# A change to a kernel

A Trainium2 kernel in Tile. Each change is traced through the code before it is run; then its result is given, and at the end why.

## The inputs

From the reference program:

~~~python
D_MODEL = 1024
BATCH = 1
SEQ = 512
DEPTH = 2
F32 = jnp.float32
N_BRANCHES = 4
BRANCH_WIDTH = 512
NORM_EPS = 1e-6
CHUNK = 64
GLA_HEADS = 4
GLA_DK = 64
GLA_DV = BRANCH_WIDTH // GLA_HEADS
GLA_KEY = GLA_HEADS * GLA_DK
GLA_RANK = 16
GLA_GATE_TEMP = 16.0
RET_HEADS = 4
RET_DK = 64
RET_DV = BRANCH_WIDTH // RET_HEADS
RET_KEY = RET_HEADS * RET_DK
ROPE_BASE = 10000.0
LRU_BLOCKS = 8
LRU_BLOCK_DIM = BRANCH_WIDTH // LRU_BLOCKS
CONV_WIDTH = 4
LRU_C = 8.0
S5_GROUP = 16
S5_GROUPS = BRANCH_WIDTH // S5_GROUP
S5_STATE = 64
S5_BLOCK = 128
IN_SIZES = (GLA_KEY, GLA_KEY, BRANCH_WIDTH, GLA_RANK, BRANCH_WIDTH,
            RET_KEY, RET_KEY, BRANCH_WIDTH, BRANCH_WIDTH,
            BRANCH_WIDTH, BRANCH_WIDTH,
            BRANCH_WIDTH, BRANCH_WIDTH)
IN_COLS = sum(IN_SIZES)
kernel_name = 'hybrid_gla_retnet_rglru_s5_gated_merge'
~~~

The reference program's inputs, by name, type and shape:

~~~text
x: float32 [1, 512, 1024]
norm_gain: float32 [2, 1024]
w_in: float32 [2, 1024, 5136]
gla_w_lr: float32 [2, 16, 256]
gla_b_lr: float32 [2, 256]
gla_norm_gain: float32 [2, 512]
ret_norm_gain: float32 [2, 512]
ret_norm_bias: float32 [2, 512]
lru_conv_w: float32 [2, 4, 512]
lru_conv_b: float32 [2, 512]
lru_w_a: float32 [2, 8, 64, 64]
lru_b_a: float32 [2, 512]
lru_w_x: float32 [2, 8, 64, 64]
lru_b_x: float32 [2, 512]
lru_lambda: float32 [2, 512]
s5_a_re: float32 [2, 32, 64]
s5_a_im: float32 [2, 32, 64]
s5_b_re: float32 [2, 32, 64, 16]
s5_b_im: float32 [2, 32, 64, 16]
s5_c_re: float32 [2, 32, 16, 64]
s5_c_im: float32 [2, 32, 16, 64]
s5_d: float32 [2, 512]
s5_log_dt: float32 [2, 32]
s5_glu_w: float32 [2, 512, 512]
s5_glu_b: float32 [2, 512]
w_merge_gate: float32 [2, 4, 1024, 1024]
w_branch: float32 [2, 4, 512, 1024]
w_out: float32 [2, 1024, 1024]
final_norm_gain: float32 [1024]
~~~

## The kernel

This version passes the check below. Parts that the changes do not touch are left out, as marked.

~~~python
from contextlib import ExitStack
from math import factorial as fac
import numpy as np
import concourse.bacc as bacc
import concourse.bass as bass
import concourse.tile as tile
from concourse import mybir
from concourse.bass_utils import run_bass_kernel_spmd
F32 = mybir.dt.float32
F32R = mybir.dt.float32r
I32 = mybir.dt.int32
AF = mybir.ActivationFunctionType
ALU = mybir.AluOpType
ADD, SUB, MUL = ALU.add, ALU.subtract, ALU.mult
AX = mybir.AxisListType
DEPTH, T, D, W = 2, 512, 1024, 512
P, NT, KD, KW = 128, 4, 8, 4
EPS = 1e-6
HEADS, DK, DV = 4, 64, 128
GROUPS = 32
NE = 8
# ... lines 22 to 28 left out
def chunk_plan():
# ... lines 30 to 46 left out
    def merge(b):
        for m in range(8):
            plan.append(("c", f"g{b}", m * 128))
            if m % 2 == 1:
                plan.append(("b", f"b{b}", (m - 1) * 128))
    win("gv", "t")
    win("gg", "c")
    win("gq", "c")
    win("gk", "c")
    win("su", "c")
# ... lines 57 to 66 left out
    plan.append(("b", "glu", 0))
    plan.append(("b", "glu", 256))
# ... lines 69 to 86 left out
def hybrid_kernel(tc, x, wch, wgv, pcols, wlr, lrubd, s5a, s5bc, s5d, gains, ident_d, smask_d, rmask_d, rope_d,
                  gtab_d, perm_d, out, dbg=None):
    nc = tc.nc
    act, dve, pool, pe, sp = nc.scalar, nc.vector, nc.gpsimd, nc.tensor, nc.sync
    es = ExitStack()
    cp = es.enter_context(tc.tile_pool(name="const", bufs=1))
# ... lines 93 to 97 left out
    dp = es.enter_context(tc.tile_pool(name="dram", bufs=1, space=bass.MemoryType.DRAM))
    es.enter_context(tc.manual_schedule(engines={mybir.EngineType.PE}))
    uid = [0]
    def nm(s):
        uid[0] += 1
        return f"{s}_{uid[0]}"
# ... lines 104 to 107 left out
    def one(tag, shape, dt=F32, bufs=1):
        return sm.tile(list(shape), dt, tag=tag, name=nm(tag), bufs=bufs)
# ... lines 110 to 113 left out
    def pss(shape=(P, 512)):
        return pp.tile(list(shape), F32, tag="ps", name=nm("ps"))
    def const(shape, dt=F32):
        return cp.tile(list(shape), dt, name=nm("c"))
    def dump(name, ap):
        if dbg is not None and name in dbg:
# ... lines 120 to 126 stand in the diff
        sp.dma_start(t, src[tt * P:(tt + 1) * P, :])
        return t
    def load_gain(i):
        t = big("S4", [P, D])
        sp.dma_start(t, gains[i:i + 1, :].to_broadcast([P, D]))
        return t
    neghalf = const([P, 4])
    dve.memset(neghalf, -0.5)
    ebase = const([P, 36])
    dve.memset(ebase, float(np.float32(np.e)))
    one_col = const([P, 1])
    dve.memset(one_col, 1.0)
    warm = const([P, 1])
    act.activation(warm, one_col, AF.Exp)
    sgn = const([P, 2])
    dve.memset(sgn[:64, 0:1], -1.0)
    dve.memset(sgn[64:, 0:1], 1.0)
    dve.memset(sgn[:64, 1:2], 1.0)
    dve.memset(sgn[64:, 1:2], -1.0)
    gcol = const([P, 2])
    for h in range(HEADS):
        dve.memset(gcol[64 * (h % 2):64 * (h % 2) + 64, h // 2:h // 2 + 1], float(GAMMA[h] ** 64))
# ... lines 149 to 162 stand in the diff
        def add(self, gen, wait=0):
            g = [self.now + wait, gen]
            self.gens.append(g)
            return g
        def _step(self, g):
            try:
                g[0] = self.now + (next(g[1]) or 1)
# ... lines 170 to 184 left out
    queue = [(l, j) for l in range(DEPTH) for j in range(NCH)]
# ... lines 186 to 188 left out
    def emit_raw():
# ... lines 190 to 192 left out
        sp.dma_start(raw, wch[l, j] if j > 1 else wgv[l, j])
        raws[nxt[0]] = raw
        nxt[0] += 1
    def emit_split(i):
        raw = raws.pop(i)
        hi = wp.tile(list(raw.shape), F32R, tag="hi", name=nm("hi"), bufs=WB)
        lo = wp.tile(list(raw.shape), F32R, tag="lo", name=nm("lo"), bufs=WB)
        act.activation(hi, raw, AF.Copy)
# ... lines 201 to 211 left out
    def get_weight(kind, mat):
# ... lines 213 to 218 left out
        return ready.pop((l, j))
    def mm3(ps, parts, per=2):
        n = len(parts)
        for i, (lh, ll, rh, rl) in enumerate(parts):
# ... lines 223 to 227 left out
    def split(dst_h, dst_l, src, scale=None):
        if scale is None:
            act.activation(dst_h, src, AF.Copy)
            dve.tensor_tensor(dst_l, src, dst_h.bitcast(F32), SUB)
# ... lines 232 to 236 left out
        dve.tensor_scalar(ms, ss, scale, EPS, op0=MUL, op1=ADD)
# ... lines 238 to 255 left out
    def turn_to_u(hg, tt, uh, ul):
        for j in range(2):
# ... lines 258 to 260 left out
            src = ps.rearrange("p (k t) -> p k t", k=4)
# ... lines 262 to 268 left out
    def proj_t(evac, mat="in", n=256, before=None):
# ... lines 270 to 273 left out
        per = 512 // n
        for tp in range(NT // per):
# ... lines 276 to 278 left out
            for j in range(per):
                ts = slice((per * tp + j) * P, (per * tp + j + 1) * P)
# ... lines 281 to 283 left out
    def proj_w(evac, mat, xh, xl, between=None, sets=((0, 1), (2, 3))):
        ws = []
        for tts in sets:
            ps = {}
            for kq in range(4):
                if kq == len(ws):
                    ws.append([w.rearrange("p (k c) -> p k c", k=2) for w in get_weight("w", mat)])
                for tt in tts:
                    ts = slice(tt * P, (tt + 1) * P)
# ... lines 293 to 307 left out
        act.activation(t, ps, AF.Tanh, scale=0.5)
        dve.scalar_tensor_tensor(dst, t, 1.0, ps, op0=ADD, op1=MUL)
    def s5_params(l, pc):
# ... lines 311 to 320 left out
        step, el = ev[:, :32], ev[:, 32:36]
        q = one("q64", [P, 6, 4])
        d, wv, w2, pv, mx = q[:, 0], q[:, 1], q[:, 2], q[:, 3], q[:, 4]
# ... lines 324 to 330 left out
        dve.scalar_tensor_tensor(pv, pv, 1.0, wv, op0=ADD, op1=MUL)
# ... lines 332 to 338 left out
        mag, th, n, r, z, ps_, pc_, sn, cs, abr, abi, t0, den, fre, fim, t1 = (w[:, i] for i in range(16))
# ... lines 340 to 387 left out
        ca = one("s5ca", [P, 2, 5, G])
        va = one("s5va", [P, 2, 4, G])
# ... lines 390 to 400 left out
        for tau in range(4):
            k = 3 - tau
            dve.tensor_copy(va[:, 0, tau], ca[:, 0, k])
            dve.tensor_scalar(va[:, 1, tau], ca[:, 1, k], sgn[:, 0:1], None, op0=MUL)
        dve.tensor_scalar(ca[:, 0], ca[:, 0], sgn[:, 1:2], None, op0=MUL)
        bt = one("s5bt", [P, 2, G, 16])
        at = one("s5at", [P, 2, G, 8])
        c4, sg4 = wx[:, 0], wx[:, 1]
        double(sn, cs, sg4, c4)
        double(sg4, c4, sn, cs)
        dve.tensor_scalar(sg4, sn, sgn[:, 1:2], None, op0=MUL)
        dve.tensor_copy(c4, cs)
        tmp = [one(t, [P, G, 8]) for t in ("sw", "r1", "gt", "cos")]
        def grow(tab, m, c, s):
            b = lambda a: a[:, :, None].to_broadcast([P, G, m])
# ... lines 416 to 422 left out
        for tab, nlev in ((bt, 4), (at, 3)):
            pool.memset(tab[:, 0, :, 0:1], 1.0)
            pool.memset(tab[:, 1, :, 0:1], 0.0)
            for lev in range(nlev):
                grow(tab, 1 << lev, c4, sg4)
                double(sg4, c4, sn, cs)
                dve.tensor_copy(sg4, sn)
                dve.tensor_copy(c4, cs)
        return dict(f=pt, ca=ca, va=va, bt=bt, at=at, spl=spl)
    def s5_scan(l, par, uc, sd, gap):
        st = {}
        def u_of(e):
            return uc[e // 4][:, 2 * (e % 4):2 * (e % 4) + 2]
        def prep(e):
            g0 = 4 * e
            bc = one("bc", [P, 4, 4, 16], bufs=2)
            sp.dma_start(bc, s5bc[l, e])
            Pq, Qq, CP, CQ = (bc[:, i] for i in range(4))
            bb = one("bb", [P, 4, 4, 16])
            def fb(i):
                return par["f"][:, i, g0:g0 + 4, None].to_broadcast([P, 4, 16])
            for dst, a, b, fi in ((0, Pq, Qq, 1), (1, Qq, Pq, 2)):
                pool.tensor_tensor(bb[:, dst], a, fb(0), MUL)
                pool.tensor_tensor(bb[:, 2], b, fb(fi), MUL)
                pool.tensor_tensor(bb[:, dst], bb[:, dst], bb[:, 2], ADD)
            Bb, Bs = bb[:, 0], bb[:, 1]
            va, ca = par["va"], par["ca"]
            x1, x2 = one("x1", [P, 4, 4, 16]), one("x2", [P, 4, 4, 16])
            vc = lambda i: va[:, i, :, g0:g0 + 4].rearrange("p k g -> p g k")[:, :, :, None].to_broadcast([P, 4, 4, 16])
# ... lines 452 to 461 stand in the diff
            pool.tensor_tensor(x1, ce(CP), cc(0), MUL)
            pool.tensor_tensor(x2, ce(CQ), cc(1), MUL)
            pool.tensor_tensor(cazs[e % 3], x1, x2, SUB)
        def angles(e):
            g0 = 4 * e
            cos, sin = one("cos", [P, 4, 8, 16]), one("sin", [P, 4, 8, 16])
            m1 = one("kt", [P, 4, 8, 16])
            ab = lambda i: par["at"][:, i, g0:g0 + 4, :, None].to_broadcast([P, 4, 8, 16])
            bb2 = lambda i: par["bt"][:, i, g0:g0 + 4, None, :].to_broadcast([P, 4, 8, 16])
            pool.tensor_tensor(cos, ab(0), bb2(0), MUL)
            pool.tensor_tensor(m1, ab(1), bb2(1), MUL)
            pool.tensor_tensor(cos, cos, m1, SUB)
            pool.tensor_tensor(sin, ab(0), bb2(1), MUL)
            pool.tensor_tensor(m1, ab(1), bb2(0), MUL)
            pool.tensor_tensor(sin, sin, m1, ADD)
# ... lines 477 to 517 stand in the diff
            gt = one("gt", [P, 4, P])
            for g in range(4):
                dve.tensor_tensor_scan(gt[:, g], par["f"][:, 3, g0 + g:g0 + g + 1].to_broadcast([P, P]), r1[:, g],
                                       0.0, MUL, ADD)
            yield 4
            sw = one("sw", [P, 4, P])
            pin(act.activation(sw[:64], gt[64:], AF.Copy))
            pin(act.activation(sw[64:], gt[:64], AF.Copy))
            hp = one("r1", [P, 4, P])
            dve.tensor_tensor(gt, gt, cos, MUL)
            pool.tensor_tensor(sw, sw, sin, MUL)
# ... lines 529 to 545 stand in the diff
                act.activation(w2, y, AF.Square)
                pool.tensor_scalar(w2, w2, 0.044715, 1.0, op0=MUL, op1=ADD)
                pool.tensor_tensor(w2, w2, y, MUL)
                yield
                act.activation(w2, w2, AF.Tanh, scale=float(np.sqrt(2 / np.pi)))
                dve.scalar_tensor_tensor(y, w2, 1.0, y, op0=ADD, op1=MUL)
        for i in range(NE + 2):
            if i < NE:
                prep(i)
# ... lines 555 to 565 stand in the diff
            if 1 <= i <= NE:
                yield from scan(i - 1)
            yield 2
            next(gelu, None)
    def attention(q, k, kt, v, S, decay, mask, norm, final, gap):
        def scores(t, R):
            for hp in range(2):
                for par in range(2):
                    for c in range(2):
                        cs = slice((2 * t + c) * 64, (2 * t + c) * 64 + 64)
                        pe.matmul(R[par][64 * c:64 * c + 64, hp * 64:hp * 64 + 64], k(64 * par, hp, cs),
# ... lines 577 to 585 stand in the diff
                    for n in ns:
                        r, h = slice(64 * (n % 2), 64 * (n % 2) + 64), 2 * hp + par
                        pe.matmul(R[n % 2][64 * par:64 * par + 64, P + hp * DV:P + hp * DV + DV],
                                  kt[r, n // 2, h * 64:(h + 1) * 64], v[r, n // 2, h * DV:(h + 1) * DV],
                                  start=True, stop=True)
        def update(n, R):
            src = R[n % 2][:, P:3 * P].rearrange("p (a b) -> p a b", a=2)
            if n == 0:
                dve.tensor_copy(S[:, 1], src)
                return
# ... lines 596 to 640 stand in the diff
    uh, ul = big("uh", [P, KD, T], F32R), big("ul", [P, KD, T], F32R)
    ident = const([P, P])
    sp.dma_start(ident, ident_d)
    ht = [load_h(x, 0)]
    gain = load_gain(0)
    emit_raw()
    ht.append(load_h(x, 1))
# ... lines 648 to 650 left out
    for tt in range(NT):
# ... lines 652 to 658 left out
        firsts.append((hg, ss))
# ... lines 660 to 665 left out
    smask = const([P, 64], I32)
    sp.dma_start(smask, smask_d)
    rmask = const([P, 2, 2, 64])
    sp.dma_start(rmask, rmask_d)
    sp.dma_start(perm, perm_d)
    rope = const([P, 2, NT, 64])
    sp.dma_start(rope, rope_d)
    gtab = const([P, 2, HEADS])
    sp.dma_start(gtab, gtab_d)
    def layer_params(l):
        pc = one("pc", [P, NPC], bufs=2)
        sp.dma_start(pc, pcols[l])
        hc = one("hc", [P, 6, 4], bufs=2)
        for i, name in enumerate(("ggain", "rgain", "rbias", "ba", "bx", "gb")):
            pool.tensor_scalar(hc[:, i], pc[:, PC[name][0]:PC[name][0] + 4], 0.5, None, op0=MUL)
        wr = one("kt", [48, 256])
        sp.dma_start(wr, wlr[l])
        wl = one("wlr", [48, 256], F32R)
        act.activation(wl, wr, AF.Copy)
        dve.tensor_tensor(wl[32:], wr[32:], wl[32:].bitcast(F32), SUB)
        sd = one("sd", [P, 16])
        sp.dma_start(sd, s5d[l])
        return pc, hc, wl, sd
    lp = layer_params(0)
    s5p = s5_params(0, lp[0])
    for l in range(DEPTH):
        pc, hc, wlr_sb, sd = lp
        col = lambda name, i: pc[:, PC[name][0] + i:PC[name][0] + i + 1]
        v = big("v8", [P, NT, W])
        lt = one("lt", [P, NT, 48], F32R)
        def evac_gv(tt, ps):
            act.activation(v[:, tt, :256], ps[:, :256], AF.Copy)
            g = ps[:, None, 256:].to_broadcast([P, 2, 16])
            l3 = lt[:, tt].rearrange("p (a r) -> p a r", a=3)
            act.activation(l3[:, 0::2], g, AF.Copy)
# ... lines 701 to 705 left out
        dec = one("dec", [P, 2, 8])
        def gla_decay():
            yield 1
            plr = pss()
            for tt in range(NT):
                pe.transpose(plr[:48, tt * P:(tt + 1) * P], lt[:, tt].bitcast(F32), ident)
            lr = s2([48, T], F32R)
            act.activation(lr, plr[:48], AF.Copy)
            yield 2
            for hp in range(2):
                z = pss()
                pe.matmul(z, wlr_sb[:, hp * P:(hp + 1) * P], lr, start=True, stop=True)
                act.activation(E[:, 1, hp], z, AF.Abs, bias=col("blr", hp))
                dve.tensor_scalar(E[:, 0, hp], z, col("blr", hp), 0.0, op0=ADD, op1=ALU.min)
            act.activation(E[:, 1], E[:, 1], AF.Exp, scale=-1.0)
            act.activation(E[:, 1], E[:, 1], AF.Ln, bias=one_col)
# ... lines 722 to 725 left out
            act.activation(E[:, 0], cum, AF.Exp, scale=1.0 / 16)
            act.activation(E[:, 1], cum, AF.Exp, scale=-1.0 / 16)
            for hp in range(2):
                dve.tensor_copy(dec[:, hp], E[:, 0, hp, 63::64])
                cv = cum[:, hp].rearrange("p (n c) -> p n c", c=64)
                pool.tensor_tensor(kt_[:, hp].rearrange("p (n c) -> p n c", c=64),
                                   cv[:, :, 63:64].to_broadcast([P, 8, 64]), cv, SUB)
            act.activation(kt_, kt_, AF.Exp, scale=1.0 / 16)
        gd = bg.add(gla_decay())
        proj_t(lambda tp, ps: act.activation(v[:, 2 * tp:2 * tp + 2, 256:], ps, AF.Copy))
        sil = big("sil8", [P, 4, T])
        for m in range(4):
            silu2(sil[:, m], proj_c())
        bg.finish(gd)
        for hp in range(2):
            ps = proj_c()
            dve.scalar_tensor_tensor(E[:, 0, hp], ps, DK ** -0.5, E[:, 0, hp], op0=MUL, op1=MUL)
        for hp in range(2):
# ... lines 744 to 747 left out
        S = big("S4", [P, 4, 2, DV])
        def gla_core(E=E, kt_=kt_, v=v, sil=sil, oh=oh, ol=ol, S=S, dec=dec, hc=hc):
            kt = one("kt", [P, NT, 256])
            for t2 in range(2):
                pt = pss([P, 2, 2, P])
                for j in range(2):
                    for hp in range(2):
                        tt = 2 * t2 + j
# ... lines 756 to 763 stand in the diff
                    act.activation(sq[:, par], po[par], AF.Square)
                ss = tiny([P, 2, 2])
                dve.tensor_reduce(ss, sq, axis=AX.X, op=ADD)
                r = rstd_of(ss.rearrange("p a b -> p (a b)"), HEADS, 1.0 / DV).rearrange("p (a b) -> p a b", a=2)
                on = s2([P, 2, 2, DV])
# ... lines 769 to 779 stand in the diff
        gg_ = bg.add(gla_core(), 3)
        uc = [big(f"uc{i}", [P, 8, P]) for i in range(2)]
        for i in range(2):
# ... lines 783 to 792 stand in the diff
            t0 = 4 * (m % 2)
            wbd = one("wbd", [P, 2, P])
            sp.dma_start(wbd, lrubd[l, :, m::4])
            wbh, wbl = one("wbh", [P, 2, P], F32R), one("wbl", [P, 2, P], F32R)
            split(wbh, wbl, wbd)
# ... lines 798 to 800 left out
            act.activation(xc, ps, AF.Identity, scale=cw(3), bias=col("cb", m))
# ... lines 802 to 804 left out
            yield 9
            def gate(i):
                g = psm()
                for n, (a, b) in enumerate(((wbh, xh), (wbh, xl), (wbl, xh))):
# ... lines 809 to 812 left out
            act.activation(tr, pa, AF.Tanh, scale=0.5, bias=hc[:, 3, m:m + 1])
            yield 1
# ... lines 815 to 817 left out
            act.activation(gl, px, AF.Tanh, scale=0.5, bias=hc[:, 4, m:m + 1])
            act.activation(tl, tr, AF.Tanh, scale=spl[:, 0, m:m + 1], bias=spl[:, 0, m:m + 1])
            act.activation(rl, tr, AF.Exp, scale=spl[:, 2, m:m + 1], bias=spl[:, 2, m:m + 1])
# ... lines 821 to 830 left out
            dve.scalar_tensor_tensor(of[:, m], xc, 0.5, of[:, m], op0=MUL, op1=MUL)
        lbs = []
        for m in range(4):
# ... lines 834 to 836 left out
            lbs.append(bg.add(lru_block(m, ps, ofl)))
# ... lines 838 to 840 left out
        s5g = bg.add(s5_scan(l, s5p, uc, sd, 16), 1)
        acc = [None] * KD
        def split_o(of):
            oh, ol = big("oh", [P, KW, T], F32R), big("ol", [P, KW, T], F32R)
            for k in range(KW):
                split(oh[:, k], ol[:, k], of[:, k])
            return oh, ol
        def merge(b, oh, ol, first, finish=None, of=None):
            bw, ts = None, []
            for m in range(KD):
                if m % 2 == 0:
                    for j in range(2):
                        gps = proj_c(f"g{b}")
                        if m == j == 0 and of is not None:
                            oh, ol = split_o(of)
                        ts.append(s2())
                        act.activation(ts[-1], gps, AF.Tanh, scale=0.5)
                    bw = [w.rearrange("p (m k c) -> p m k c", m=2, k=KW) for w in get_weight("b", f"b{b}")]
                t = ts[m]
                ps = psm()
                mm3(ps, [(bw[0][:, m % 2, k], bw[1][:, m % 2, k], oh[:, k], ol[:, k]) for k in range(KW)])
                if first:
# ... lines 863 to 871 left out
        krot, qrot = big("c4b", [P, NT, 256]), big("c4a", [P, NT, 256])
        rT = big("e8", [P, 4, T])
        u_hi, u_lo = (lambda k, ts, t=t: t[:, k, ts] for t in (uh, ul))
        def rotate(tt, ps):
            xg = s2([P, 2, HEADS, 64])
            dve.tensor_tensor(xg, ps.rearrange("p (a h d) -> p a h d", a=2, h=HEADS),
                              gtab[:, :, :, None].to_broadcast([P, 2, HEADS, 64]), MUL)
            m1 = s2([P, 2 * HEADS, 2, 32])
# ... lines 880 to 882 left out
            for hf in range(2):
                pool.tensor_tensor(m1[:, :, hf], xv[:, :, 1 - hf],
                                   s[:, hf][:, None, :].to_broadcast([P, 2 * HEADS, 32]), MUL)
            dve.tensor_tensor(xv, xv, c[:, None].to_broadcast([P, 2 * HEADS, 2, 32]), MUL)
            xf = xg.rearrange("p a h d -> p a (h d)")
            mf = m1.rearrange("p (a h) s d -> p a (h s d)", a=2)
            for a, dst in ((1, krot), (0, qrot)):
                dve.tensor_tensor(dst[:, tt], xf[:, a], mf[:, a], ADD)
            def turn():
                yield 14
                pt = pss([P, 4, P])
                for i in range(4):
                    src = (qrot, krot)[i // 2]
                    pe.transpose(pt[:, i], src[:, tt, (i % 2) * P:(i % 2 + 1) * P], ident)
                act.activation(rT[:, :, tt * P:(tt + 1) * P], pt, AF.Copy)
            bg.add(turn())
        proj_w(rotate, "in", u_hi, u_lo)
        rv = big("v8", [P, NT, W])
        proj_w(lambda tt, ps: act.activation(rv[:, tt], ps, AF.Copy), "in", u_hi, u_lo)
        silt = big("sil8", [P, 4, T])
# ... lines 903 to 910 stand in the diff
                    dve.bn_stats(bs[:, h], po[h % 2][:, h // 2])
                    dve.bn_aggr(mv[:, h], bs[:, h])
                r = rstd_of(mv[:, :, 1], HEADS, 1.0)
                on = s2([P, HEADS, DV])
                for h in range(HEADS):
# ... lines 916 to 926 stand in the diff
        rstate = {}
        def start_ret():
            yield 8
            rstate["S"] = big("S4", [P, 4, 2, DV])
            rstate["of"] = big("of8", [P, KW, T])
            yield from ret_core(rstate["S"], rstate["of"])
        dump(f"o_lru{l}", ofl)
        rg = bg.add(start_ret())
        merge(2, None, None, False, of=ofl)
        bg.finish(rg)
        dump(f"o_ret{l}", rstate["of"])
        merge(1, None, None, False, of=rstate["of"])
        sils = [None] * 4
# ... lines 940 to 951 stand in the diff
        for m in range(4):
            split(yh[:, m], yl[:, m], y5n[:, m])
            silu2(of5[:, m], proj_c())
        yhf, ylf = (t.rearrange("p c n t -> p c (n t)") for t in (yh, yl))
        gw = None
        for m in range(4):
# ... lines 958 to 962 left out
            act.activation(t, ps, AF.Tanh, scale=0.25, bias=hc[:, 5, m:m + 1])
# ... lines 964 to 967 left out
        if l < DEPTH - 1:
# ... lines 969 to 971 left out
        def finish(m, t):
            if m % 4 == 0:
                mh.append(big(("v8", "e8")[m // 4], [P, 4, T], F32R))
                ml.append(big(("sil8", "of8")[m // 4], [P, 4, T], F32R))
            dve.tensor_tensor(t, t, acc[m], ADD)
            split(mh[m // 4][:, m % 4], ml[m // 4][:, m % 4], t, scale=0.5)
        mh, ml = [], []
        merge(3, None, None, False, finish, of=of5)
        hsrc = x if l == 0 else h_dram
        ht = [load_h(hsrc, tt) for tt in range(NT)]
        gain = load_gain(l + 1)
        sst = [sum_tile(2) for _ in range(NT)]
        hgs = [hg_tiles(tt) for tt in range(NT)]
        last = l == DEPTH - 1
        if not last:
            uh, ul = big("uh", [P, KD, T], F32R), big("ul", [P, KD, T], F32R)
        for j in range(2):
            cs = slice(j * 512, (j + 1) * 512)
            def evac(tt, ps, j=j, cs=cs):
                dve.tensor_tensor(ht[tt][:, cs], ps, ht[tt][:, cs], ADD)
                sumsq(sst[tt][:, j:j + 1], ht[tt][:, cs])
                (dve if j else pool).tensor_tensor(hgs[tt][j], ht[tt][:, cs], gain[:, cs], MUL)
# ... lines 994 to 996 left out
                if not last:
                    sp.dma_start(h_dram[tt * P:(tt + 1) * P, :], ht[tt])
                    return
                for i in range(2):
                    sp.dma_start(out[tt * P:(tt + 1) * P, i * 512:(i + 1) * 512], hgs[tt][i])
            def between(tt, j=j):
# ... lines 1003 to 1006 left out
            proj_w(evac, "out", lambda k, ts: mh[k // 4][:, k % 4, ts], lambda k, ts: ml[k // 4][:, k % 4, ts], between,
                   sets=((0, 1), (2,), (3,)) if j else ((0, 1), (2, 3)))
        def before(tt, hgs=hgs, uh=uh, ul=ul):
# ... lines 1010 to 1012 left out
def shape_tables():
    i = np.arange(P)
    ident = np.eye(P, dtype=np.float32)
    j, q = i[:, None], i[None, :]
    smask = ((j % 64) <= i[None, :64]).astype(np.int32)
    g = np.array(GAMMA)
    rmask = np.where(((j % 64) <= i[None, :64])[:, None, :], (g ** -64.0)[None, :, None], 0.0)
    rmask = rmask.reshape(P, 2, 2, 64).transpose(0, 2, 1, 3)
    rmask = np.ascontiguousarray(rmask).astype(np.float32)
    half = 32
    inv = (np.float32(10000.0) ** (-np.arange(half, dtype=np.float32) / np.float32(half))).astype(np.float32)
    ang = (np.arange(T, dtype=np.float32)[:, None] * inv[None, :]).astype(np.float32).astype(np.float64)
    c, s = np.cos(ang), np.sin(ang)
# ... lines 1026 to 1033 stand in the diff
    a = {k: np.asarray(v) for k, v in inp.items()}
    wch = np.empty((DEPTH, NCH, P, 1024), np.float32)
    for l in range(DEPTH):
        mats = {"in": a["w_in"][l], "out": a["w_out"][l], "glu": a["s5_glu_w"][l]}
        for b in range(4):
            mats[f"g{b}"] = a["w_merge_gate"][l, b]
            mats[f"b{b}"] = a["w_branch"][l, b]
        for j, e in enumerate(PLAN):
            M = mats[e[1]]
            c0 = e[2]
            if e[0] == "c":
                t = M[:, c0:c0 + 128].reshape(8, P, 128).transpose(1, 0, 2)
            elif e[0] == "w":
                t = M[e[3] * 256:(e[3] + 1) * 256, c0:c0 + 512].reshape(2, P, 512).transpose(1, 0, 2)
            elif e[0] == "t":
                t = M[e[3] * 512:(e[3] + 1) * 512, c0:c0 + 256].reshape(4, P, 256).transpose(1, 0, 2)
            else:
                t = M[:, c0:c0 + 256].reshape(4, P, 2, 128).transpose(1, 2, 0, 3)
            wch[l, j] = t.reshape(P, 1024)
    o, s = OFF["glr"]
    glr = a["w_in"][:, :, o:o + s].reshape(DEPTH, 2, 4, P, 16).transpose(0, 1, 3, 2, 4)
    wgv = np.concatenate([wch[:, :2].reshape(DEPTH, 2, P, 4, 256), glr], 4).reshape(DEPTH, 2, P, 1088)
    wlr = np.concatenate([a["gla_w_lr"]] * 3, 1)
    pc = np.empty((DEPTH, P, NPC), np.float32)
    for name, key in (("blr", "gla_b_lr"), ("ggain", "gla_norm_gain"), ("rgain", "ret_norm_gain"),
# ... lines 1059 to 1061 left out
        pc[:, :, o:o + s] = a[key].reshape(DEPTH, s, P).transpose(0, 2, 1)
    o, s = PC["cw"]
    pc[:, :, o:o + s] = a["lru_conv_w"].reshape(DEPTH, 4, 4, P).transpose(0, 3, 2, 1).reshape(DEPTH, P, 16)
    bd = np.zeros((DEPTH, P, 8, P), np.float32)
    for i, key in enumerate(("lru_w_a", "lru_w_x")):
# ... lines 1067 to 1069 left out
    s5a = np.empty((DEPTH, P, 3, GROUPS), np.float32)
    for h in range(2):
        r = slice(64 * h, 64 * h + 64)
        s5a[:, r, 0] = a["s5_a_re"].transpose(0, 2, 1)
        s5a[:, r, 1] = a["s5_a_im"].transpose(0, 2, 1)
        s5a[:, r, 2] = a["s5_log_dt"][:, None, :]
    br, bi = (a[k].transpose(0, 2, 1, 3) for k in ("s5_b_re", "s5_b_im"))
# ... lines 1077 to 1083 stand in the diff
            "wlr": wlr, "lrubd": bd, "s5a": s5a, "s5bc": s5bc, "s5d": np.ascontiguousarray(s5d), "gains": gains,
            "ident": ident, "smask": smask, "rmask": rmask, "rope": rope, "gtab": gtab, "perm": perm}
def kernel(**inputs):
    ins = layouts(inputs)
    nc = bacc.Bacc("TRN2", target_bir_lowering=False, num_devices=1, dynamic_dma_scratch_size=1024)
    arrays, args = {}, []
    for name, arr in ins.items():
        arrays[f"in_{name}"] = arr
        args.append(nc.dram_tensor(f"in_{name}", arr.shape, mybir.dt.from_np(arr.dtype), kind="ExternalInput").ap())
    args.append(nc.dram_tensor("out_0", (T, D), F32, kind="ExternalOutput").ap())
# ... lines 1094 to 1096 left out
    return np.ascontiguousarray(r.results[0]["out_0"]).reshape(1, T, D)
~~~

## The check

Each version is built for the chip and then run in the instruction-level simulator with its race detector on. The run must end, and the outputs must be finite and agree with the reference within bounds. A version can fail by a data race, a semaphore race, a deadlock, NaN or inf, wrong values, a read of memory that it has not written, or a refusal by the build. The simulator fills memory that was never written with NaN and refuses most reads of bytes that still belong to an earlier tile. Tile gives a tile its slot at its first write; tiles of one tag take their slots in the order in which the code first writes them, while other ready work may be reordered; a deadlock over slots is found when the kernel is built.

## Change 1, to the kernel above

~~~diff
--- before.py
+++ after.py
@@ -120,7 +120,12 @@
             sp.dma_start(dbg[name], ap)
     def pin(ins):
         return tc.keep_in_program_order(ins)
+    def behind(ins, earlier):
+        tc.add_manual_dep(ins.ins, earlier.ins.name, mybir.DependencyInfo(mybir.DependencyClass.Sync,
+                                                                  mybir.DependencyReason.DATA), reason="bank")
     h_dram = dp.tile([T, D], F32, name="h_dram")
+    su_dram = [dp.tile([P, 2, 4, P], F32, name=f"su_dram{i}") for i in range(2)]
+    y_dram = [dp.tile([P, 8, P], F32, name=f"y_dram{i}") for i in range(2)]
     HTAG = ("c4a", "c4b", "uc0", "uc1")
     def load_h(src, tt):
         t = big(HTAG[tt], [P, D])
@@ -149,14 +154,12 @@
     resetm = const([P, 8, 64], mybir.dt.bfloat16)
     pool.memset(resetm, 1.0)
     pool.memset(resetm[:, :, 0:1], 0.0)
-    sczero = const([P, 2, 2, P])
-    vz = const([P, 2, 4, 2, 16])
-    vz3 = const([P, 4, 4, 2, 16])
+    sczero = const([P, 2, 2, 64])
+    pool.memset(sczero, 0.0)
+    vz, vz3 = const([P, 4, 4, 16]), const([P, 4, 4, 16])
     cazs = [const([P, 4, 5, 16]) for _ in range(3)]
-    perm = const([P, P + 2])
-    tzs = [const([P, 2, P]) for _ in range(2)]
-    for t in (sczero, vz3, *tzs):
-        pool.memset(t, 0.0)
+    perm = const([P, 64 + 4])
+    tzs = [const([P, 2, 64]) for _ in range(2)]
     class Bg:
         def __init__(self):
             self.now, self.gens = 0, []
@@ -452,10 +455,9 @@
             ve = lambda t: t[:, :, None, :].to_broadcast([P, 4, 4, 16])
             pool.tensor_tensor(x1, ve(Bb), vc(0), MUL)
             pool.tensor_tensor(x2, ve(Bs), vc(1), MUL)
-            for gg in range(2):
-                pool.tensor_tensor(vz[:, :, :, gg], x1[:, gg::2], x2[:, gg::2], ADD)
-                b3 = lambda t: t[:, gg::2, 3][:, :, None].to_broadcast([P, 2, 4, 16])
-                pool.tensor_tensor(vz3[:, gg::2, :, gg], b3(x1), b3(x2), ADD)
+            pool.tensor_tensor(vz, x1, x2, ADD)
+            b3 = lambda t: t[:, :, 3, None, :].to_broadcast([P, 4, 4, 16])
+            pool.tensor_tensor(vz3, b3(x1), b3(x2), ADD)
             x1, x2 = one("x1", [P, 4, 5, 16]), one("x2", [P, 4, 5, 16])
             cc = lambda i: ca[:, i, :, g0:g0 + 4].rearrange("p k g -> p g k")[:, :, :, None].to_broadcast([P, 4, 5, 16])
             ce = lambda t: t[:, :, None, :].to_broadcast([P, 4, 5, 16])
@@ -477,41 +479,58 @@
             st["cos"] = cos.rearrange("p g a b -> p g (a b)")
             st["sin"] = sin.rearrange("p g a b -> p g (a b)")
         def taps(e):
-            pv = pss([P, 2, P])
+            pv = pss()
+            pk = pv[:, 2 * P:3 * P].rearrange("p (a b) -> p a b", a=2)
+            pv = pv[:, :2 * P].rearrange("p (a b) -> p a b", a=2)
             for pr in range(2):
-                pe.transpose(pv[:, pr], vz[:, pr].rearrange("p a b c -> p (a b c)"), ident)
-            pk = pss([P, 4, 64])
-            for g in range(4):
-                pe.matmul(pk[:, g], vz3[:, g].rearrange("p a b c -> p (a b c)"), cazs[e % 3][:, g, 0:4],
-                          start=True, stop=True)
+                pe.transpose(pv[:, pr], vz[:, 2 * pr:2 * pr + 2].rearrange("p a b c -> p (a b c)"), ident)
             st["taps"] = pv, pk
+        def lags(e):
+            pk = st["taps"][1]
+            for pr in range(2):
+                for gg in range(2):
+                    g = 2 * pr + gg
+                    pe.matmul(pk[64 * gg:64 * gg + 64, pr], vz3[:, g].rearrange("p a b -> p (a b)"),
+                              cazs[e % 3][:, g, 0:4], start=False, stop=True, skip_group_check=True)
         def factors(e):
             pv, pk = st.pop("taps")
-            vt = one("vt", [P, 4, P])
-            for gg in range(2):
-                act.activation(vt[:, gg::2], pv, AF.Copy, scale=perm[:, P + gg:P + gg + 1])
+            vt = one("vt", [P, 2, P])
+            act.activation(vt, pv, AF.Copy)
             st["vt", e] = vt
             tz = tzs[e % 2]
-            tzv = tz.rearrange("p r (g c) -> p (r g) c", g=2)
-            for j in range(4):
-                act.activation(tzv[32 * j:32 * j + 32, :, 16 * j:64], pk[32 * j:32 * j + 32, :, 0:64 - 16 * j],
-                               AF.Copy)
+            step = lambda j: perm[:, 64 + j:65 + j]
+            act.activation(tz, pk, AF.Copy, scale=step(0))
+            for j in range(1, 4):
+                dve.scalar_tensor_tensor(tz[:, :, 16 * j:], pk[:, :, :64 - 16 * j], step(j), tz[:, :, 16 * j:],
+                                         op0=MUL, op1=ADD)
             for pr in range(2):
                 i = 2 * e + pr
-                dve.scalar_tensor_tensor(tz[:, pr], perm[:, :P], sd[:, i:i + 1], tz[:, pr], op0=MUL, op1=ADD)
+                dve.scalar_tensor_tensor(tz[:, pr], perm[:, :64], sd[:, i:i + 1], tz[:, pr], op0=MUL, op1=ADD)
         def states(e):
             u2, vt = u_of(e), st.pop(("vt", e))
-            pst = pss([P, 4, P])
-            for g in range(4):
-                pe.matmul(pst[:, g], vt[:, g], u2[:, g // 2], start=True, stop=True)
-            st["pst"] = pst
+            for pr in range(2):
+                for gg in range(2):
+                    r = slice(64 * gg, 64 * gg + 64)
+                    for c in range(2):
+                        pe.matmul(st["bank"][gg][64 * c:64 * c + 64, pr * P:pr * P + P],
+                                  vt[r, pr, 64 * c:64 * c + 64], u2[r, pr], start=pr == 0, stop=True,
+                                  skip_group_check=True)
+            st["pst"] = [b[:, :2 * P].rearrange("p (a b) -> p a b", a=2) for b in st["bank"]]
+        def direct(e, alone):
+            u2, tz = u_of(e), tzs[e % 2]
+            for pr in range(2):
+                for gg in range(2):
+                    r = slice(64 * gg, 64 * gg + 64)
+                    pe.matmul(st["bank"][gg][r, (2 + pr) * P:(3 + pr) * P], tz[r, pr], u2[r, pr],
+                              start=alone and pr == 0, stop=False, skip_group_check=True)
         def scan(e):
             g0, pst, cos, sin = 4 * e, st.pop("pst"), st["cos"], st["sin"]
             sw = one("sw", [P, 4, P])
-            act.activation(sw[:64], pst[64:], AF.Copy)
-            act.activation(sw[64:], pst[:64], AF.Copy)
             r1 = one("r1", [P, 4, P])
-            dve.tensor_tensor(r1, pst, cos, MUL)
+            for gg in range(2):
+                act.activation(sw[:64, gg::2], pst[gg][64:], AF.Copy)
+                act.activation(sw[64:, gg::2], pst[gg][:64], AF.Copy)
+                dve.tensor_tensor(r1[:, gg::2], pst[gg], cos[:, gg::2], MUL)
             pool.tensor_tensor(sw, sw, sin, MUL)
             dve.tensor_tensor(r1, r1, sw, ADD)
             yield 3
@@ -529,17 +548,18 @@
             dve.memset(hp[:, :, 0:1], 0.0)
             dve.tensor_tensor(hp[:, :, 1:P], gt[:, :, 0:P - 1], sw[:, :, 0:P - 1], SUB)
             st["hp", e] = hp
-        def outputs(e):
-            u2, hp, caz, tz = u_of(e), st.pop(("hp", e)), cazs[e % 3], tzs[e % 2]
-            py = pss([P, 2, P])
-            for pr in range(2):
-                pe.matmul(py[:, pr], tz[:, pr], u2[:, pr], start=pr == 0, stop=False, skip_group_check=True)
+        def outputs(e, bank):
+            u2, hp, caz = u_of(e), st.pop(("hp", e)), cazs[e % 3]
             for pr in range(2):
                 for gg in range(2):
                     g = 2 * pr + gg
-                    pe.matmul(py[64 * gg:64 * gg + 64, pr], caz[:, g, 1:5].rearrange("p a b -> p (a b)"), hp[:, g],
-                              start=False, stop=True, skip_group_check=True)
-            act.activation(u2, py, AF.Copy)
+                    pe.matmul(bank[gg][64 * gg:64 * gg + 64, (2 + pr) * P:(3 + pr) * P],
+                              caz[:, g, 1:5].rearrange("p a b -> p (a b)"), hp[:, g], start=False, stop=True,
+                              skip_group_check=True)
+            yield
+            for gg in range(2):
+                r = slice(64 * gg, 64 * gg + 64)
+                act.activation(u2[r], bank[gg][r, 2 * P:].rearrange("p (a b) -> p a b", a=2), AF.Copy)
             if e % 2 == 1:
                 y = uc[e // 4][:, 4 * (e // 2 % 2):4 * (e // 2 % 2) + 4].rearrange("p a n -> p (a n)")
                 w2 = s2()
@@ -555,11 +575,18 @@
             if 1 <= i <= NE:
                 angles(i - 1)
             yield gap - 8
+            if i < NE:
+                taps(i)
+            if i >= 1:
+                st["bank"] = [pss() for _ in range(2)]
             if 1 <= i <= NE:
                 states(i - 1)
+            if i >= 2:
+                direct(i - 2, i > NE)
+            gelu = outputs(i - 2, st["bank"]) if i >= 2 else iter(())
+            next(gelu, None)
             if i < NE:
-                taps(i)
-            gelu = outputs(i - 2) if i >= 2 else iter(())
+                lags(i)
             next(gelu, None)
             if i < NE:
                 factors(i)
@@ -577,9 +604,7 @@
                                   q(64 * par, hp, cs), start=True, stop=True)
         def masks(R):
             for par in range(2):
-                for c in range(2):
-                    r = slice(64 * c, 64 * c + 64)
-                    mask(sczero[r, par, :, r], R[par][r, :P].rearrange("p (a b) -> p a b", a=2), par, r)
+                mask(sczero[:, par], R[par][:, :P].rearrange("p (a b) -> p a b", a=2), par)
         def kv(ns, R):
             for hp in range(2):
                 for par in range(2):
@@ -596,45 +621,59 @@
             for hp in range(2):
                 dve.scalar_tensor_tensor(S[:, (n + 1) % 4, hp], S[:, n % 4, hp], decay(hp, n), src[:, hp], op0=MUL,
                                          op1=ADD)
-        def values(t):
-            po = []
-            for par in range(2):
-                po.append(pss([P, 2, DV]))
+        def values(t, po, swap):
+            ins = []
+            for c in range(2):
+                par = c ^ swap
+                r = slice(64 * c, 64 * c + 64)
                 for hp in range(2):
-                    h = 2 * hp + par
-                    pe.matmul(po[par][:, hp], sczero[:, par, hp], v[:, t, h * DV:(h + 1) * DV], start=hp == 0,
-                              stop=False, skip_group_check=True)
-            return po
+                    h, o = 2 * hp + par, 64 * (c ^ hp)
+                    ins.append(pe.matmul(po[par][o:o + 64, hp], sczero[r, par, hp], v[r, t, h * DV:(h + 1) * DV],
+                                         start=swap == 1, stop=False, skip_group_check=True))
+            return ins
         def inter(t, po):
             for hp in range(2):
                 for par in range(2):
                     for c in range(2):
-                        n = 2 * t + c
+                        n, o = 2 * t + c, 64 * (c ^ hp)
                         if n == 0:
                             continue
-                        pe.matmul(po[par][64 * c:64 * c + 64, hp], q(64 * par, hp, slice(n * 64, n * 64 + 64)),
+                        pe.matmul(po[par][o:o + 64, hp], q(64 * par, hp, slice(n * 64, n * 64 + 64)),
                                   S[64 * par:64 * par + 64, n % 4, hp], start=False, stop=True,
                                   skip_group_check=True)
+        def halves(t, h):
+            for c in range(2):
+                o = 64 * (c ^ (h // 2))
+                yield slice(o, o + 64), slice(t * P + 64 * c, t * P + 64 * c + 64)
+        def turned(on):
+            pT = pss([P, HEADS, P])
+            for h in range(HEADS):
+                pe.transpose(pT[:, h], on(h), ident)
+            return pT
         on = None
         for t in range(-1, NT + 1):
+            between = t == NT - 1
+            if t >= 1 and not between:
+                pT = turned(on)
             if 0 <= t < NT:
-                po = values(t)
-            if t >= 1:
-                pT = pss([P, HEADS, P])
-                for h in range(HEADS):
-                    pe.transpose(pT[:, h], on(h), ident)
-            if 0 <= t < NT:
-                inter(t, po)
+                po = [pss([P, 2, DV]) for _ in range(2)]
+                first = values(t, po, 1)[-1]
+            if between:
+                pT = turned(on)
             ns = [n for n in (2 * t + 1, 2 * t + 2) if 0 <= n < 7]
             if t + 1 < NT:
                 R = [pss() for _ in range(2)]
                 scores(t + 1, R)
                 kv(ns, R)
+            if 0 <= t < NT:
+                behind(values(t, po, 0)[0], first)
+                inter(t, po)
+            if t + 1 < NT:
                 masks(R)
                 for n in ns:
                     update(n, R)
             if t >= 1:
-                final(t - 1, pT)
+                final(t - 1, pT, halves)
             if 0 <= t < NT:
                 on = norm(po)
             yield gap
@@ -756,8 +795,8 @@
                         pe.transpose(pt[:, j, hp], kt_[:, hp, tt * P:(tt + 1) * P], ident)
                 act.activation(kt[:, 2 * t2:2 * t2 + 2], pt.rearrange("p j a b -> p j (a b)"), AF.Copy)
             yield 3
-            def mask(dst, src, par, r):
-                dve.copy_predicated(dst, smask[r, None, :].to_broadcast([64, 2, 64]), src)
+            def mask(dst, src, par):
+                dve.copy_predicated(dst, smask[:, None, :].to_broadcast([P, 2, 64]), src)
             def norm(po):
                 sq = s2([P, 2, 2, DV])
                 for par in range(2):
@@ -769,11 +808,15 @@
                 for par in range(2):
                     dve.tensor_tensor(on[:, par], po[par], r[:, par, :, None].to_broadcast([P, 2, DV]), MUL)
                 return lambda h: on[:, h % 2, h // 2]
-            def final(t, pT):
+            def final(t, pT, halves):
                 ts = slice(t * P, (t + 1) * P)
                 p = s2([P, HEADS, P])
-                for h in range(HEADS):
+                for h in range(2):
                     dve.scalar_tensor_tensor(p[:, h], pT[:, h], hc[:, 0, h:h + 1], sil[:, h, ts], op0=MUL, op1=MUL)
+                for h in range(2, HEADS):
+                    for i, (cs, hs) in enumerate(halves(t, h)):
+                        dve.scalar_tensor_tensor(p[:, h, 64 * i:64 * i + 64], pT[:, h, cs], hc[:, 0, h:h + 1],
+                                                 sil[:, h, hs], op0=MUL, op1=MUL)
                 split(oh[:, :, ts], ol[:, :, ts], p)
             yield from attention(lambda b, hp, cs: E[b:b + 64, 0, hp, cs], lambda b, hp, cs: E[b:b + 64, 1, hp, cs],
                                  kt, v, S, lambda hp, n: dec[:, hp, n:n + 1], mask, norm, final, 6)
@@ -783,10 +826,11 @@
             su = big("c4a", [P, 2, 4, P])
             for j in range(2):
                 act.activation(su[:, j], proj_c().rearrange("p (n t) -> p t n", t=4), AF.Copy)
+            sp.dma_start(su_dram[i], su)
             uv = uc[i].rearrange("p (c q) n -> p c q n", q=4)
-            for q in range(4):
-                for tau in range(4):
-                    sp.dma_start(uv[32 * tau:32 * tau + 32, :, q, :], su[32 * q:32 * q + 32, :, tau, :])
+            sv = su_dram[i].rearrange("(q g r) c t n -> g t r c q n", g=2, r=16)
+            for j in range(8):
+                sp.dma_start(uv[16 * j:16 * j + 16], sv[j // 4, j % 4])
         ofl = big("of8", [P, KW, T])
         spl = s5p["spl"]
         def lru_block(m, ps, of):
@@ -903,8 +947,8 @@
         for m in range(4):
             silu2(silt[:, m], proj_c())
         def ret_core(S, of):
-            def mask(dst, src, par, r):
-                dve.tensor_tensor(dst, src, rmask[r, par], MUL)
+            def mask(dst, src, par):
+                dve.tensor_tensor(dst, src, rmask[:, par], MUL)
             def norm(po):
                 bs, mv = tiny([P, HEADS, 6]), tiny([P, HEADS, 2])
                 for h in range(HEADS):
@@ -916,11 +960,12 @@
                     dve.tensor_scalar(on[:, h], po[h % 2][:, h // 2], mv[:, h, 0:1], r[:, h:h + 1], op0=SUB,
                                       op1=MUL)
                 return lambda h: on[:, h]
-            def final(t, pT):
+            def final(t, pT, halves):
                 ts = slice(t * P, (t + 1) * P)
                 for h in range(HEADS):
-                    act.activation(of[:, h, ts], pT[:, h], AF.Identity, scale=hc[:, 1, h:h + 1],
-                                   bias=hc[:, 2, h:h + 1])
+                    for d, cs in [(ts, slice(0, P))] if h < 2 else [(hs, cs) for cs, hs in halves(t, h)]:
+                        act.activation(of[:, h, d], pT[:, h, cs], AF.Identity, scale=hc[:, 1, h:h + 1],
+                                       bias=hc[:, 2, h:h + 1])
                 pool.tensor_tensor(of[:, :, ts], of[:, :, ts], silt[:, :, ts], MUL)
             yield from attention(lambda b, hp, cs: rT[b:b + 64, hp, cs], lambda b, hp, cs: rT[b:b + 64, 2 + hp, cs],
                                  krot, rv, S, lambda hp, n: gcol[:, hp:hp + 1], mask, norm, final, 6)
@@ -940,12 +985,10 @@
         bg.finish(s5g)
         y5 = big("v8", [P, 4, 4, P])
         for i in range(2):
-            uv = uc[i].rearrange("p (c q) n -> p c q n", q=4)
-            for q in range(4):
-                for gg in range(2):
-                    for tau in range(4):
-                        r0, r1 = 32 * q + 16 * gg, 64 * gg + 16 * tau
-                        sp.dma_start(y5[r0:r0 + 16, 2 * i:2 * i + 2, tau, :], uv[r1:r1 + 16, :, q, :])
+            sp.dma_start(y_dram[i], uc[i])
+            yv = y_dram[i].rearrange("(g t r) (c q) n -> q g r c t n", g=2, r=16, q=4)
+            for j in range(8):
+                sp.dma_start(y5[16 * j:16 * j + 16, 2 * i:2 * i + 2], yv[j // 2, j % 2])
         y5n = y5.rearrange("p c t n -> p c n t")
         yh, yl = big("e8", [P, 4, P, 4], F32R), big("sil8", [P, 4, P, 4], F32R)
         of5 = big("of8", [P, KW, T])
@@ -1026,8 +1069,8 @@
     rope = np.stack([np.concatenate([c, c], 1), np.concatenate([-s, s], 1)])
     rope = rope.reshape(2, NT, P, 64).transpose(2, 0, 1, 3).astype(np.float32)
     gt = np.stack([g[None, :] ** (i[:, None] % 64 + 1.0), DK ** -0.5 * g[None, :] ** (63.0 - i[:, None] % 64)], 1)
-    perm = np.eye(P, dtype=np.float32).reshape(P, 4, 2, 16).transpose(0, 2, 1, 3).reshape(P, P)
-    perm = np.concatenate([perm, i[:, None] // 16 % 2 == np.arange(2)], 1).astype(np.float32)
+    perm = i[:, None] % 64 == np.arange(64)
+    perm = np.concatenate([perm, i[:, None] // 16 % 4 == np.arange(4)], 1).astype(np.float32)
     return ident, smask, rmask, np.ascontiguousarray(rope), np.ascontiguousarray(gt.astype(np.float32)), \
         np.ascontiguousarray(perm)
 def layouts(inp):
@@ -1077,7 +1120,7 @@
     cr, ci = (a[k].transpose(0, 3, 1, 2) for k in ("s5_c_re", "s5_c_im"))
     full = np.stack([np.concatenate(t, 1) for t in ((br, bi), (bi, br), (cr, ci), (ci, cr))], 2)
     s5bc = np.ascontiguousarray(full.reshape(DEPTH, P, 4, NE, 4, 16).transpose(0, 3, 1, 2, 4, 5))
-    s5d = a["s5_d"].reshape(DEPTH, 16, 1, 32).repeat(4, 2).reshape(DEPTH, 16, P).transpose(0, 2, 1)
+    s5d = a["s5_d"].reshape(DEPTH, 16, 2, 1, 16).repeat(4, 3).reshape(DEPTH, 16, P).transpose(0, 2, 1)
     gains = np.concatenate([a["norm_gain"], a["final_norm_gain"][None]], 0)
     ident, smask, rmask, rope, gtab, perm = shape_tables()
     return {"x": np.ascontiguousarray(a["x"].reshape(T, D)), "wch": wch, "wgv": wgv, "pcols": pc,
~~~

### Trace

1. Hunks in order.
- `behind` adds a Sync edge. `su_dram` and `y_dram` are new DRAM tiles.
- `sczero` becomes [P,2,2,64]. `vz` and `vz3` become [P,4,4,16], `perm` becomes [P,68], and `tzs` become [P,2,64]. The memsets of `vz3` and `tzs` go.
- `prep` writes `vz` and `vz3` whole.
- `taps`/`lags` put the transposes and lag products in one bank. `factors` masks by `step(j)`.
- `states`, `direct` and `outputs` share two banks, `st["bank"]`. `scan` reads two banks. The NE loop is reordered.
- Attention: one `mask` call per par, `values` split by `swap`, rows placed at `64*(c^hp)`, then `turned`, `halves` and both `final`s.
- The `su` and `y5` shuffles go through DRAM. The `perm` and `s5d` host layouts change.

2. New DRAM tiles: could the two `su_dram` tiles share one slot with bufs=1? `const` takes many simultaneously live tiles from a bufs=1 pool with only distinct names, and these names are distinct too. Each layer writes `su_dram[i]` before reading it, and Tile tracks the tiles, so the write-then-read through DRAM gets its semaphore.

3. The u layout. `"(q g r) c t n -> g t r c q n"` has 4·2·16=128. j=0 gives g=0,t=0 to rows 0..15; j=5 gives g=1,t=1 to rows 80..95; j=7 gives rows 112..127. Each piece is [16,2,4,128] on both sides, and all 128 rows of `uc[i]` are written. Row = 64g+16t+r. On the way back, `"(g t r) (c q) n -> q g r c t n"` with j=5 gives q=2,g=1 to `y5` rows 80..95, which is channel 32·2+16. This agrees with the old `r0 = 32*q+16*gg`. The last dim is contiguous and the SBUF partition dim leads. The patterns have four dims; the Trainium skill gives no limit that four breaks.

4. Are the matrices in the same order? `vz[:, 2*pr:2*pr+2]` flattens to (gg,tau,r), so its transpose has rows 64gg+16tau+r, matching u. The host `s5d`, reshaped (16,2,1,16) and repeated 4 on axis 3, is (gg,tau,r). `perm[:, :64]` is 1 where i%64 equals the column, so the D term lands on the tau diagonal. Mask `i//16%4 == j` selects the 16-row block j. All consistent.

5. `factors`: is `tz` defined before it is read, without its memset? `act.activation(tz, pk, AF.Copy, scale=step(0))` covers [P,2,64]. Then j=1 adds pk columns 0..47 to tz columns 16..63, and j=3 adds columns 0..15 to 48..63. Block j thus holds pk shifted by 16j, zero below, as the old copies gave. Only one tensor input is PSUM, which is legal for VectorE. `vz3` is wholly written by one add, with `b3` broadcasting tau 3.

6. Written bits in the `taps` bank. `lags` uses `start=False` on columns 256..383; can old bits be set there? The passing code puts four transposes into reused `pT` banks and obtains no sums, so the transposes carry the clearing flag. Per the Trainium skill's PSUM page, that clears the whole 2 KiB bank over the quadrants written, here all four. The lag products then meet clear bits and overwrite. The products for pr=0 and pr=1 use disjoint columns, and gg selects disjoint quadrants. The fill is complete before `factors` reads.

7. `states` and `direct` bits. For pr=0, gg=0,1 and c=0,1, each start clears rows 64c of bank gg. For pr=1 there is no start, and columns 128..255 are clear, so it overwrites. At i=2, `direct(0, False)` writes columns 256..511 without start onto cleared bits and overwrites; `outputs(0)` then adds. At i=8, `states(7)` runs and `direct(6, 8>8=False)` relies on it. At i=9 there is no `states`, `alone` is True, pr=0 clears rows r, and pr=1 overwrites. At i=1 only `states(0)` runs. The bits hold on every trip.

8. Row tiles on one bank. The skill says two row tiles must not write one bank × quadrant together. `states` reads partitions 64gg and writes bank gg; `direct` does likewise. Hence each bank sees one 64-row tile. `outputs` has K=128 and follows `direct` in bank 1. Is that a collision between a tile at row 64 and the whole array? The K=128 product also needs rows 64..127 of the array, so it is not an independent disjoint tile beside the first. The skill does not spell out this overlapping case; some doubt stays here.

9. Buffer rotation in s5. `factors(i)` writes `tzs[i%2]`, the buffer `direct(i-2)` reads, but `direct` is issued earlier. `states(i-1)` pops vt before `factors(i)` rewrites it. `cazs` of i and i-2 differ mod 3. `direct` reads u2 before the evacuation writes it. `outputs` now has an extra yield, and the loop has an extra `next`: matmuls, then evacuation with Square, then Tanh after `yield 2`. The sequence remains complete, and `iter(())` has a default for its `next`. `pst` is read by `scan` before its first `yield 3`. Three banks are taken in place of four.

10. `values`. With swap=1: c=0 goes to po[1], hp0 rows 0..63, hp1 rows 64..127; c=1 goes to po[0], hp0 rows 64..127, hp1 rows 0..63. All four start on separate bank×quadrant pairs, so no start clears another's bits. With swap=0: c=0 to po[0], hp0 rows 0..63, where only hp1 columns have bits, so it overwrites; c=1 to po[1], hp0 rows 64..127, likewise. Every cell is filled once, then `inter` adds at `64*(c^hp)`.

11. Does swap=0 collide with swap=1? Bank 0 is first written from row tile 1 and then from row tile 0, which queue order alone does not protect. `behind(values(t, po, 0)[0], first)` makes the first swap=0 matmul wait on the last swap=1 matmul; the skill's TensorE page says matmuls complete in program order, so all four are done. `inter` uses row tile par on bank par, the same as swap=0 (c=par). `scores` and `kv` also keep row tile = bank index.

12. Does `masks(R)` overwrite `sczero` too early? It has been moved below `values(t, po, 0)` and `inter`, so all reads precede it. At t=-1, `masks` fills the tile for t=0. GLA relies on zeros where `smask` is 0: the memset gives them, and the retention mask writes products with 0 there, which stay zero for layer 1. `update` for n=2t+1, 2t+2 writes S slots 2t+2, 2t+3 mod 4, away from the 2t, 2t+1 that `inter` reads.

13. Unswapping. `turned` turns rows into columns. For h=2,3, c=0 gives pT columns 64..127 to time t·128..+63, and c=1 gives columns 0..63. GLA pairs `p` slot i with `hs`; retention writes `hs` from `cs`. h<2 keeps straight order. The norms are per row and head, so the swap does not mix statistics.

14. Slots. At most pT, po, po, R, R are held in attention, as before. At t=3 the order is po, po, pT with no R. The `ps` count is in left-out lines, but demand does not grow and no first write waits on a later one.

15. Weighing: nothing followed to a failure. The riskiest new access is swap=0 of `values` onto banks just written from the other row tile, closed by `behind(values(t, po, 0)[0], first)`. Next is the K=128 `outputs` behind the 64-row `direct`, then the four-dim DMAs. The forecast is a pass.

Verdict before the run: it passes the check (chance of passing: 80 in 100).

### Result

The version failed with a data race.

~~~text
PsumBankConflict: PSUM bank conflict (core 0): PE WRITE(ps_181_1165) and the earlier PE WRITE(ps_181_1165) both use PSUM bank 7, partitions 0-31, and nothing orders them: the earlier instruction is PE instruction #518 and engine PE is only synchronized with PE instructions through #478. PSUM collision: two Tensor Engine matmuls from different row tiles (stationary operands at SBUF partitions 64 and 0, tiling mode 64x64) write the same PSUM bank quadrant (partitions 0-63 and 0-63) without ordering. The PE array runs different row tiles of one tiling mode concurrently; on trn2 this is NRT error 1004 (PSUM_COLLISION) at 4 or more fp32 columns per matmul and silently wrong sums at 1-2 columns.
Prior Instruction I-1170 :  PE Matmult out=[dt.float32@ps_181_1165_set+128:[[256, 64], [1, 128]]] in=[dt.float32@v8_84_432_set+131328:[[2048, 64], [1, 128]], dt.float32@c_8_103_set+16448:[[256, 64], [1, 64]]] start_tensor_calc=True stop_tensor_calc=False tile_size=(64, 64) tile_position=(64, 0) 
Current Instruction I-1189 :  PE Matmult out=[dt.float32@ps_181_1165_set:[[256, 64], [1, 128]]] in=[dt.float32@v8_84_432_set:[[2048, 64], [1, 128]], dt.float32@c_8_103_set:[[256, 64], [1, 64]]] start_tensor_calc=False stop_tensor_calc=False tile_size=(64, 64) tile_position=(0, 0) 
~~~

## Trying a fix

Step 11 met this pair and trusted `behind`. The prior write, PE #518, takes rows 64..127 into columns 128..255 of partitions 0-63: swap=1, c=1, hp=1, hence `first` itself. The current write, rows 0..63 into columns 0..127, is swap=0, c=0, hp=0, hence `values(t, po, 0)[0]`. So the manual edge names exactly these two instructions, yet PE is synchronized only through #478. The edge from PE to PE has left no wait that covers #518, likely because Tile takes its own queue order as enough there. Queue order does not separate row tiles. The line at fault is `first = values(t, po, 1)[-1]`, which makes a TensorE instruction the thing waited on. A repair has to supply a completion wait through another engine. A ScalarE read of what #518 wrote does so and keeps the 64-row products. All calls of `behind` are this one.

~~~diff
--- before.py
+++ after.py
@@ -658,5 +658,6 @@
             if 0 <= t < NT:
                 po = [pss([P, 2, DV]) for _ in range(2)]
-                first = values(t, po, 1)[-1]
+                values(t, po, 1)
+                first = act.activation(warm[:64], po[0][:64, 1, 0:1], AF.Copy)
             if between:
                 pT = turned(on)
~~~

The read needs the last swap=1 product, and the first swap=0 product must wait for the read, by the edge and by the shared bank. Matmuls complete in order, so both banks are covered. `warm` already exists and is read nowhere in the printed code, so no space is added. The read falls in an open group, on written elements. The remaining risks are the edge across engines and a later fault, such as the K=128 `outputs` or the DRAM shuffles; a pass is likelier. Chance of passing: 77 in 100.

The patched version passed the check.

The pass bears out that a completion wait was missing; the patched version was not run on a chip. This is a cure: `values(t, po, 0)` now starts after a ScalarE read of the last swap=1 product, and the 64-row layout stays whole. It puts the order that `behind` was meant to give between the two rounds, with one added read per `t`. The try's "has to" is too strong: a PSUM tile for each row tile would also keep the two writes apart. The run does not separate the kept `behind` edge from Tile's bank tracking. The printed code shows no other place to mend.

## Why change 1 failed

The message and the Trainium skill's PSUM page give the rule: different row tiles of one tiling mode must not write one bank quadrant unordered. Tile adds nothing beyond queue order between two TensorE accesses to one bank of one tile. Before the change, `sczero[:, par, hp]` had zero off-diagonal blocks, so each value matmul spanned all rows, and `inter` gave bank par only row tile 64·par.

On a chip an overlap means error 1004 at 128 columns. Scores and kv matmuls stand between the pair, and the TensorE page has matmuls start and end in program order, so actual overlap is unclear (not run).

The trace in hindsight. Step 11 went wrong. It picked the right pair and the right hazard, and said that queue order alone does not protect it. It then closed on "makes the first swap=0 matmul wait on the last swap=1 matmul". That took the name `DependencyClass.Sync` for a semaphore wait. Nothing printed shows an increment on `first` or a wait on the later matmul, and both sit on the PE queue under `manual_schedule`. With a ScalarE instruction as `first`, the patched version passes with the call of `behind` unchanged.

Step 15 named this as the riskiest access, closed by the same unproved line. Step 10's placement and bit count are right, but they concern written bits, not collisions. Step 8's open doubt about `outputs` after `direct` was not the fault: the patched version keeps that code and passes the simulator.

To carry over. When matmuls are cut into row tiles, list the row tile of every write to each bank quadrant. Where two of one tiling mode differ, do not accept a manual same-engine dependency as a completion wait unless something shows that a wait is really emitted.
